# A change to a kernel

A Trainium2 kernel in Tile for eight cores. Each change is traced through the code before it is run; then its result is given, and at the end why.

## The inputs

From the reference program:

~~~python
D_MODEL = 2048
BATCH = 1
SEQ = 256
DEPTH = 1
CHUNK = 64
N_META = 16
EPS = 1e-6
D_SC = D_MODEL
SC_KERNEL = 3
MB_EXPAND = 2
D_INNER = MB_EXPAND * D_MODEL
MB_HEADDIM = 64
MB_HEADS = D_INNER // MB_HEADDIM
MB_GROUPS = 8
MB_STATE = 128
MB_CONV = 4
D_BC = MB_GROUPS * MB_STATE
D_XBC = D_INNER + 2 * D_BC
N_BRANCH = 2
D_FF = 5504
FFN_KERNEL = 3
IN_SIZES = (D_SC, D_SC, D_SC, D_INNER, D_XBC, MB_HEADS, N_BRANCH * D_MODEL)
D_IN_PROJ = 3 * D_SC + D_INNER + D_XBC + MB_HEADS + N_BRANCH * D_MODEL
kernel_name = "hybrid_shortconv_ssd_gated_block"
_drawn_inputs = setup_float32
def setup_float32(seed: int = 0) -> dict:
    key = jax.random.key(0)
    ks = jax.random.split(key, 24)
    f32 = jnp.float32
    nrm = lambda k, shape, s: jax.random.normal(k, shape, f32) * s
    x = nrm(ks[0], (BATCH, SEQ, D_MODEL), 1.0)
    meta_tokens = nrm(ks[1], (N_META, D_MODEL), 1.0)
    norm1_g = 1.0 + nrm(ks[2], (DEPTH, D_MODEL), 0.05)
    w_in = nrm(ks[3], (DEPTH, D_MODEL, D_IN_PROJ), D_MODEL ** -0.5)
    b_gate = nrm(ks[4], (DEPTH, N_BRANCH * D_MODEL), 0.1)
    sc_conv_w = nrm(ks[5], (DEPTH, SC_KERNEL, D_SC), SC_KERNEL ** -0.5)
    mb_conv_w = nrm(ks[6], (DEPTH, MB_CONV, D_XBC), MB_CONV ** -0.5)
    mb_conv_b = nrm(ks[7], (DEPTH, D_XBC), 0.01)
    dt0 = jnp.exp(jax.random.uniform(ks[8], (DEPTH, MB_HEADS), f32)
                  * (math.log(0.1) - math.log(0.001)) + math.log(0.001))
    dt_bias = dt0 + jnp.log(-jnp.expm1(-dt0))
    a_log = jnp.log(jax.random.uniform(ks[9], (DEPTH, MB_HEADS), f32, 1.0, 16.0))
    d_skip = 1.0 + nrm(ks[10], (DEPTH, MB_HEADS), 0.1)
    mb_norm_g = 1.0 + nrm(ks[11], (DEPTH, D_INNER), 0.05)
    w_a = nrm(ks[12], (DEPTH, D_SC, D_MODEL), D_SC ** -0.5)
    w_m = nrm(ks[13], (DEPTH, D_INNER, D_MODEL), D_INNER ** -0.5)
    w_o = nrm(ks[14], (DEPTH, D_MODEL, D_MODEL), D_MODEL ** -0.5)
    norm2_g = 1.0 + nrm(ks[15], (DEPTH, D_MODEL), 0.05)
    w_up = nrm(ks[16], (DEPTH, D_MODEL, 2 * D_FF), D_MODEL ** -0.5)
    ffn_conv_w = nrm(ks[17], (DEPTH, FFN_KERNEL, D_FF), FFN_KERNEL ** -0.5)
    ffn_conv_b = nrm(ks[18], (DEPTH, D_FF), 0.01)
    w_down = nrm(ks[19], (DEPTH, D_FF, D_MODEL), D_FF ** -0.5)
    normf_g = 1.0 + nrm(ks[20], (D_MODEL,), 0.05)
    return {"x": x, "meta_tokens": meta_tokens, "norm1_g": norm1_g, "w_in": w_in,
            "b_gate": b_gate, "sc_conv_w": sc_conv_w, "mb_conv_w": mb_conv_w,
            "mb_conv_b": mb_conv_b, "dt_bias": dt_bias, "a_log": a_log, "d_skip": d_skip,
            "mb_norm_g": mb_norm_g, "w_a": w_a, "w_m": w_m, "w_o": w_o, "norm2_g": norm2_g,
            "w_up": w_up, "ffn_conv_w": ffn_conv_w, "ffn_conv_b": ffn_conv_b,
            "w_down": w_down, "normf_g": normf_g}
def setup_float32(seed=0):
    import zlib
    import numpy as np
    out = dict(_drawn_inputs(seed))
    spreads = {}
    factors = {'mb_conv_b': 8.0, 'ffn_conv_b': 8.0}
    for name, (base, spread) in spreads.items():
        noise = np.random.default_rng([zlib.crc32(name.encode()), seed]).standard_normal(out[name].shape)
        drawn = base * np.exp(spread * noise) if base else spread * noise
        out[name] = __import__('jax').numpy.asarray(drawn.astype(out[name].dtype))
    for name, factor in factors.items():
        out[name] = (out[name] * factor).astype(out[name].dtype)
    return out
def setup_inputs():
    return {k: jnp.asarray(v).astype(jnp.bfloat16) for k, v in setup_float32(0).items()}
~~~

## The kernel

This version passes the check below. Parts that the changes do not touch are left out, as marked.

~~~python
from contextlib import ExitStack
import concourse.bass as bass
from concourse import mybir
from concourse.masks import make_identity
C8 = ("core_a", "core_b", "hbm")
BF = mybir.dt.bfloat16
F32 = mybir.dt.float32
I32 = mybir.dt.int32
AL = mybir.AluOpType
AF = mybir.ActivationFunctionType
GROUPS = [list(range(8))]
EPS = 1e-6
D = 2048
KT = 16
def input_shard_spec():
    return {
        "w_a": (None, None, C8),
        "w_m": (None, None, C8),
        "w_o": (None, C8, None),
        "w_down": (None, C8, None),
        "sc_conv_w": (None, None, C8),
        "ffn_conv_w": (None, None, C8),
# ... lines 23 to 28 left out
def kernel(tc, ins, outs):
    nc = tc.nc
    out = outs[0]
    V, S, P, T = nc.vector, nc.scalar, nc.gpsimd, nc.tensor
    es = ExitStack()
    with es:
        wp = es.enter_context(tc.sbuf_pool(name="wp", bufs=1))
        cp = es.enter_context(tc.sbuf_pool(name="cp", bufs=1))
        tp = es.enter_context(tc.sbuf_pool(name="tp", bufs=2))
        dp = es.enter_context(tc.tile_pool(name="dp", bufs=1, space=bass.MemoryType.DRAM))
        pp = es.enter_context(tc.psum_pool(name="pp", bufs=4))
        def acc():
            return pp.tile([128, 512], F32, name="acc", tag="acc", bufs=4)
        def tps(shape, dtype):
            return pp.tile(shape, dtype, name="tps", tag="tps", bufs=2)
        def tf(shape=(128, 288)):
            return tp.tile(list(shape), F32, name="tf", tag="tf", bufs=4)
        def tb(shape=(128, 288)):
            return tp.tile(list(shape), BF, name="tb", tag="tb", bufs=6)
        def yacc():
            return pp.tile([128, 512], F32, name="yps", tag="yps", bufs=2)
        def rsqrt(dst, x, t):
            V.tensor_scalar(dst.bitcast(I32), x.bitcast(I32), -0.5, 1597463007.0, AL.mult, AL.add)
            for _ in range(2):
                V.tensor_tensor(t, dst, dst, AL.mult)
                V.scalar_tensor_tensor(t, x, -0.5, t, AL.mult, AL.mult)
                V.scalar_tensor_tensor(dst, t, 1.5, dst, AL.add, AL.mult)
        def xchg(dst, src, stream, **kw):
            with tc.collective(replica_groups=GROUPS, shared_outs=[dst], sems=1, stream=stream) as cc:
                (recv,) = cc.sems
                inc = cc.remote_dma_broadcast_einops(dst, src, remote_sem=recv, **kw)
                cc.wait_inc(recv, inc, acquire=[dst])
        def bcast(dst, src, pat, stream):
            xchg(dst, src, stream, repeat=pat)
        def a2a(dst, src, pat, stream):
            xchg(dst, src, stream, rearrange=pat)
        def rsc(dst, src, stream, pat, **kw):
            with tc.collective(replica_groups=GROUPS, shared_outs=[dst], shared_ins=[src], sems=1, stream=stream) as cc:
                (recv,) = cc.sems
                inc = cc.remote_dma_broadcast_einops(dst, src, remote_sem=recv, reduce=pat, op=AL.add, **kw)
                cc.wait_inc(recv, inc, acquire=[dst], acquire_for_writing=[src])
        def kload(t, src, k0, k1, step):
            for q in range(k0, k1, step):
                nc.sync.dma_start(out=t[:, q:q + step, :], in_=src[:, q:q + step, :])
        def wtile(shape, name, off):
            return wp.tile(shape, BF, name=name, offset=off)
        EO = 93184
# ... lines 76 to 80 left out
        def xload(b):
            for h in range(2):
                nc.sync.dma_start(out=xt[:, b, h * 1024:(h + 1) * 1024],
                                  in_=ins["x"][0, b * 128:(b + 1) * 128, h * 1024:(h + 1) * 1024])
        xload(0)
        r1 = cp.tile([128, 128], BF, name="r1")
        r2 = cp.tile([128, 128], BF, name="r2")
        V.memset(r1[:], 0.0)
        g1r = cp.tile([16, 128], BF, name="g1r")
        S.dma_start(out=g1r[:], in_=ins["norm1_g"][0].rearrange("(k p) -> k p", p=128))
        ident = cp.tile([128, 128], BF, name="ident")
        make_identity(nc, ident[:])
        epst = cp.tile([128, 1], F32, name="epst")
        V.memset(epst[:], EPS)
        dum = cp.tile([128, 1], F32, name="dum")
        S.activation(dum[:], epst[:], AF.Sqrt)
        ones = cp.tile([128, 128], BF, name="ones")
# ... lines 98 to 110 left out
        d8 = cp.tile([8, 3], BF, name="d8")
# ... lines 112 to 118 left out
        def wload(name, off, n, col):
            t = wtile([128, 16, n], name, off)
            kload(t, wv[:, :, bass.ds(pid_s * n + col, n)], 0, 16, 4 if n == 256 else 8)
            return t
# ... lines 123 to 131 left out
        wc = wload("wc", 16384, 256, 2048)
        wh = wload("wh", 24576, 256, 4096)
        wb = wload("wb", 32768, 256, 0)
        wga = wload("wga", 68608, 256, 16448)
        wgm = wload("wgm", 76800, 256, 18496)
        ss = cp.tile([128, 24], F32, name="ss")
        rs = cp.tile([128, 4], F32, name="rs")
        xnT = wtile([128, 16, 272], "xnT", 136512)
        p1 = cp.tile([128, 58], F32, name="p1")
        V.memset(ss[:], 1.0)
        def sq_a(src, n, c, lo, hi):
            S.activation(sqa[0:n, lo:hi], src[:, lo:hi], AF.Square, accum_out=ss[0:n, c:c + 1])
        def sq_v(src, n, c, lo, hi):
            V.scalar_tensor_tensor(sqa[0:n, lo:hi], src[:, lo:hi], 1.0, src[:, lo:hi], AL.mult, AL.mult,
                                   accum_out=ss[0:n, c:c + 1])
        dgx = cp.tile([128, 2, 128], BF, name="dgx")
# ... lines 148 to 161 left out
        ET = mybir.EngineType
        d8f = cp.tile([8, 4], F32, name="d8f")
        def root_s(i, c):
            S.activation(rs[:, i:i + 1], ss[:, c + 4:c + 5], AF.Sqrt, bias=epst[:], scale=1.0 / D)
        def root_v(i):
            V.reciprocal(rs[:, i:i + 1], rs[:, i:i + 1])
        def xdiag(b):
            V.tensor_scalar(dgx[:, b, :], ident[:], rs[:, 2 * b:2 * b + 1], None, AL.mult)
        def dummies(n):
            for i in range(n):
                T.matmul(wdum[:, 0:128], ones[:], ones[:], start=True, stop=True)
        with tc.manual_schedule(engines={ET.PE, ET.Activation, ET.DVE}):
            sq_a(mt[:], 16, 8, 0, 1024)
            V.scalar_tensor_tensor(mq[:, 0:1024], mt[:, 1024:2048], 1.0, mt[:, 1024:2048], AL.mult, AL.mult,
                                   accum_out=ss[0:16, 9:10])
            pg1 = tps([128, 16], BF)
            T.transpose(pg1[:], g1r[:], ident[0:16, 0:16])
            V.tensor_copy(p1[:, 0:16], pg1[:])
            V.tensor_reduce(ss[:, 12:13], ss[:, 8:10], mybir.AxisListType.X, AL.add)
            sq_a(x0, 128, 0, 0, 576)
            sq_v(x0, 128, 1, 576, 1024)
# ... lines 183 to 186 left out
            dg = cp.tile([16, 16], BF, name="dg")
            V.tensor_scalar(dg[:], ident[0:16, 0:16], rs[0:16, 1:2], None, AL.mult)
            V.tensor_reduce(ss[:, 4:5], ss[:, 0:4], mybir.AxisListType.X, AL.add)
            dummies(22)
            pm = tps([128, 16, 16], F32)
            for k in range(16):
                T.matmul(pm[:, k, :], mt[:, k * 128:(k + 1) * 128], dg[:], start=True, stop=True)
            root_s(0, 0)
            root_v(0)
            dummies(4)
            xdiag(0)
            V.tensor_tensor(xnT[:, :, 0:16], pm[:], p1[:, 0:16].unsqueeze(2).to_broadcast([128, 16, 16]), AL.mult)
            xtrans(0)
            sq_a(x1, 128, 16, 0, 512)
            sq_v(x1, 128, 17, 512, 1024)
            sq_a(x1, 128, 18, 1024, 1536)
            sq_v(x1, 128, 19, 1536, 2048)
            V.tensor_reduce(ss[:, 20:21], ss[:, 16:20], mybir.AxisListType.X, AL.add)
            root_s(2, 16)
            root_v(2)
            xdiag(1)
            pxs = [acc() for _ in range(4)]
            def xs_part(lo, hi, k0, k1):
                for k in range(k0, k1):
                    for j in range(4):
                        T.matmul(pxs[j][:, lo:hi], wxs[:, k, j * 128:(j + 1) * 128], xnT[:, k, lo:hi],
                                 start=k == 0, stop=k == 15)
            xs_part(0, 144, 0, 11)
            xtrans(1)
            xs_part(0, 144, 11, 16)
            pdt = tps([128, 512], F32)
            for k in range(16):
                g = 32 * (k % 4)
                T.matmul(pdt[g:g + 8, 0:272], wdt[:, k, :], xnT[:, k, :], start=k < 4, stop=k >= 12,
                         tile_position=(0, g))
            pt = tps([128, 128], BF)
            T.transpose(pt[:], r1[:], ident[:])
            V.tensor_copy(p1[:, 16:46], pt[:, 0:30])
            V.tensor_copy(p1[:, 48:58], pt[:, 32:42])
            xs_part(144, 272, 0, 4)
            for j in range(4):
                for k in range(4, 16):
                    T.matmul(pxs[j][:, 144:272], wxs[:, k, j * 128:(j + 1) * 128], xnT[:, k, 144:272],
                             start=False, stop=k == 15)
            V.memset(d8f[:], 0.0)
            identf = cp.tile([8, 8], F32, name="identf")
            V.tensor_copy(identf[:], ident[0:8, 0:8])
            blk = cp.tile([128, 8, 16], F32, name="blk")
            sel8 = cp.tile([128, 8], BF, name="sel8")
            V.tensor_tensor(sel8[:], ident[:, 0:8], ident[:, 32:40], AL.add)
            V.tensor_tensor(sel8[:], sel8[:], ident[:, 64:72], AL.add)
            t16 = cp.tile([128, 16], F32, name="t16")
            V.tensor_reduce(t16[:], ident[:].rearrange("p (c i) -> p i c", i=16), mybir.AxisListType.X, AL.add)
            selc = cp.tile([128, 8, 128], BF, name="selc")
            P.memset(selc[:], 0.0)
# ... lines 242 to 245 left out
        spl = cp.tile([128, 272], BF, name="spl")
        P.memset(spl[:], 0.0)
        cmask = cp.tile([128, 272], BF, name="cmask")
        P.memset(cmask[:], 1.0)
        for o2, n in ((0, 128), (128, 128), (256, 16)):
            P.affine_select(out=cmask[:, o2:o2 + n], in_=cmask[:, o2:o2 + n], pattern=[[1, n]], compare_op=AL.is_ge, fill=0.0,
                            base=0, channel_multiplier=-1)
        sel = cp.tile([128, 8, 128], BF, name="sel")
        P.tensor_copy(sel[:], sel8[:].unsqueeze(2).to_broadcast([128, 8, 128]))
        xsT = cp.tile([128, 4, 272], BF, name="xsT")
        bct = cp.tile([128, 2, 272], BF, name="bct")
        def conv_silu(ps, dst, wi, wstep, bi):
            a = tf()
            S.activation(a[:, 0:272], ps, AF.Copy, scale=p1[:, wi + 3 * wstep:wi + 3 * wstep + 1])
            for k in (2, 1, 0):
                d = 3 - k
                V.scalar_tensor_tensor(a[:, d:272], ps[:, 0:272 - d], p1[:, wi + k * wstep:wi + k * wstep + 1], a[:, d:272],
                                       AL.mult, AL.add)
            S.activation(dst, a[:, 0:272], AF.Silu, bias=cbias[:, bi - 40:bi - 39])
        V.tensor_copy(d8f[:, 0:3], d8[:])
        S.activation(d8f[:, 3:4], d8f[:, 1:2], AF.Exp)
        dv = cp.tile([8, 272], F32, name="dv")
        du = cp.tile([8, 272], F32, name="du")
        dtT = cp.tile([8, 272], F32, name="dtT")
        acT = cp.tile([8, 272], F32, name="acT")
        one8 = cp.tile([8, 272], F32, name="one8")
        V.memset(one8[:], 1.0)
        V.tensor_scalar(dv[:], pdt[0:8, 0:272], d8f[:, 0:1], None, AL.add)
        for g in (32, 64, 96):
            V.tensor_tensor(dv[:], pdt[g:g + 8, 0:272], dv[:], AL.add)
        V.scalar_tensor_tensor(du[:], dv[:], -1.0, dv[:], AL.mult, AL.min)
        S.activation(du[:], du[:], AF.Exp)
        S.activation(du[:], du[:], AF.Ln, bias=1.0)
        cbias = cp.tile([128, 6], F32, name="cbias")
        S.activation(cbias[0:8, 0:6], du[:, 0:6], AF.Copy)
        S.activation(cbias[:], p1[:, 40:46], AF.Copy)
        V.scalar_tensor_tensor(dtT[:], dv[:], 0.0, du[:], AL.max, AL.add)
        V.tensor_scalar(dv[:], dtT[:], d8f[:, 3:4], -1.0, AL.mult, AL.mult)
        V.tensor_tensor_scan(acT[:], one8[:], dv[:], 0.0, AL.mult, AL.add)
        P.tensor_copy(spl[0:8, :], acT[:])
        P.tensor_tensor(du[:], acT[:], spl[0:8, :], AL.subtract)
        P.tensor_copy(spl[32:40, :], du[:])
        spm = cp.tile([8, 272], BF, name="spm")
# ... lines 289 to 291 left out
        P.tensor_copy(r2[0:1, 0:1], spl[64:65, 0:1])
        P.memset(r2[:], 0.0)
        P.dma_start(out=r2[0:16, :], in_=ins["norm2_g"][0].rearrange("(k p) -> k p", p=128))
        for i in range(2):
            P.dma_start(out=r2[16 + 2 * i:18 + 2 * i, :],
                        in_=ins["b_gate"][0, bass.ds(pid_g * 256 + 2048 * i, 256)].rearrange("(j p) -> j p", p=128))
        fw, fb = ins["ffn_conv_w"], ins["ffn_conv_b"]
        for k in range(3):
            P.dma_start(out=r2[24 + 6 * k:29 + 6 * k, :], in_=fw[0, k, 0:640].rearrange("(j p) -> j p", p=128))
            P.dma_start(out=r2[29 + 6 * k:30 + 6 * k, 0:48], in_=fw[0, k:k + 1, 640:688])
        P.dma_start(out=r2[42:47, :], in_=fb[0, 0:640].rearrange("(j p) -> j p", p=128))
        P.dma_start(out=r2[47:48, 0:48], in_=fb[0:1, 640:688])
        halo = dp.tile([8, 2, D], BF, name="halo")
        P.dma_start(out=halo[0], in_=ins["meta_tokens"][14:16, :])
        P.dma_start(out=halo[1:8], in_=ins["x"][0, 0:112, :].rearrange("(s i) d -> s i d", i=16)[:, 14:16, :])
        gfr = cp.tile([8, 256], BF, name="gfr")
        P.dma_start(out=gfr[:], in_=ins["normf_g"].rearrange("(c f) -> c f", c=8))
        gsel = cp.tile([8, 8, 16], BF, name="gsel")
        P.tensor_copy(gsel[:], ident[0:8, 0:8].unsqueeze(2).to_broadcast([8, 8, 16]))
        xrT = cp.tile([128, 2, 16, 18], BF, name="xrT")
        xrs = []
        for b in range(2):
            xr = wp.tile([18, D], BF, name="xr%d" % b, offset=119040 + 4608 * b)
            P.tensor_copy(xr[0:1, 0:1], spl[64:65, 0:1])
            if b == 0:
                P.dma_start(out=xr[0:2, :], in_=halo[bass.ds(pid_g, 1)].rearrange("o i d -> (o i) d"))
                P.dma_start(out=xr[2:18, :], in_=ins["x"][0, bass.ds(pid_g * 16, 16), :])
            else:
                P.dma_start(out=xr[:], in_=ins["x"][0, bass.ds(pid_g * 16 + 126, 18), :])
            xrs.append(xr)
        for j in range(4):
            conv_silu(pxs[j][:, 0:272], xsT[:, j, :], 16 + j, 4, 40 + j)
        def proj(w, c0, lo, hi=272, ps=None):
            ps = ps or acc()
            for k in range(16):
                T.matmul(ps[:, 0:hi - lo], w[:, k, c0:c0 + 128], xnT[:, k, lo:hi], start=k == 0, stop=k == 15)
            return ps
        def xdt_prep():
            xdt = cp.tile([128, 3, 512], BF, name="xdt")
            for c in range(3):
                n = 128 if c < 2 else 16
                pn = tps([128, 512], BF)
                for j in range(4):
                    T.transpose(pn[0:n, j * 128:(j + 1) * 128], xsT[:, j, c * 128:c * 128 + n], ident[:])
                V.tensor_tensor(xdt[0:n, c, :].rearrange("p (h q) -> p h q", q=64),
                                pn[0:n, :].rearrange("p (h q) -> p h q", q=64),
                                dts[c][0:n].unsqueeze(2).to_broadcast([n, 8, 64]), AL.mult)
            return xdt
        def prep():
            r8 = cp.tile([8, 64], F32, name="r8")
            V.memset(r8[:], 1.0)
            V.tensor_scalar(r8[:], r8[:], d8f[:, 2:3], None, AL.mult)
            pd8 = tps([64, 8], F32)
            T.transpose(pd8[:], r8[:], identf[:])
            dsk = cp.tile([128, 4], F32, name="dsk")
            for i in range(2):
                V.tensor_copy(dsk[64 * i:64 * i + 64, :], pd8[:].rearrange("p (j t) -> p t j", t=2)[:, i, :])
            sc = cp.tile([128, 6, 8], F32, name="sc")
            V.memset(sc[:], 0.0)
            pst = tps([128, 6, 8], F32)
            for i, src in enumerate((dtT, acT)):
                for c in range(2):
                    T.transpose(pst[:, 2 * i + c, :], src[:, c * 128:(c + 1) * 128], identf[:])
            pst2 = tps([16, 2, 8], F32)
            for i, src in enumerate((dtT, acT)):
                T.transpose(pst2[:, i, :], src[:, 256:272], identf[:])
            V.tensor_copy(sc[:, 0:4, :], pst[:, 0:4, :])
            V.tensor_copy(sc[0:16, 4:6, :], pst2[:])
            dts = [sc[:, 0, :], sc[:, 1, :], sc[:, 4, :]]
            nac = cp.tile([128, 6, 8], F32, name="nac")
            V.tensor_scalar(nac[:], sc[:], -1.0, None, AL.mult)
            nacs = [nac[:, 2, :], nac[:, 3, :], nac[:, 5, :]]
            return dts, nacs, dsk
        zz = cp.tile([128, 4, 258], BF, name="zz")
        with tc.manual_schedule(engines={ET.PE}):
            for i, w in enumerate((wB, wC)):
                ps = proj(w, 0, 0, ps=yacc())
                conv_silu(ps[:, 0:272], bct[:, i, :], 32 + 4 * i, 1, 44 + i)
                for j in range(2):
                    pz = proj(wz[i], j * 128, 14)
                    S.activation(zz[:, 2 * i + j, :], pz[:, 0:258], AF.Silu)
                    if (i, j) == (1, 0):
                        xdt = xdt_prep()
                if i == 0:
                    dts, nacs, dsk = prep()
        cbm = cp.tile([128, 432], BF, name="cbm")
        V.memset(cbm[:, 256:272], 0.0)
        pcb = tps([128, 512], F32)
        BT, CT = bct[:, 0, :], bct[:, 1, :]
        for c, (o2, n) in enumerate(((0, 128), (128, 128), (256, 16))):
            T.matmul(pcb[0:n, o2:o2 + n], BT[:, o2:o2 + n], CT[:, o2:o2 + n], start=True, stop=True)
        T.matmul(pcb[:, 272:416], BT[:, 0:128], CT[:, 128:272], start=True, stop=True)
        T.matmul(pcb[:, 416:432], BT[:, 128:256], CT[:, 256:272], start=True, stop=True)
        V.tensor_tensor(cbm[:, 0:256], pcb[:, 0:256], cmask[:, 0:256], AL.mult)
        V.tensor_tensor(cbm[0:16, 256:272], pcb[0:16, 256:272], cmask[0:16, 256:272], AL.mult)
        V.tensor_copy(cbm[:, 272:432], pcb[:, 272:432])
        y2 = cp.tile([128, 4, 258], BF, name="y2")
        yps, mms = {}, {}
        CH = ((0, 0, 128), (128, 128, 128), (256, 256, 16))
        YM = ((0, 0, 0, 128), (0, 272, 128, 144), (1, 128, 128, 128), (1, 416, 256, 16), (2, 256, 256, 16))
        for h in range(8):
            j, o = h // 2, 64 * (h % 2)
            if h % 2 == 0:
                yps[j] = yacc()
            yp = yps[j]
            pa = tps([128, 512], F32)
            ee = tp.tile([128, 432], BF, name="ee", bufs=3)
            sg = tp.tile([128, 272], F32, name="sg", bufs=3)
            T.matmul(pa[:, 0:272], sel[0:96, h, :], spl[0:96, :], start=True, stop=True)
            for c, (o2, t0, n) in enumerate(CH):
                V.tensor_scalar(sg[:, o2:o2 + n], pa[:, t0:t0 + n], nacs[c][:, h:h + 1], 0.0, AL.add, AL.min)
            S.activation(ee[:, 272:416], pa[:, 128:272], AF.Exp, bias=nacs[0][:, h:h + 1])
            S.activation(ee[:, 416:432], pa[:, 256:272], AF.Exp, bias=nacs[1][:, h:h + 1])
            S.activation(ee[:, 0:272], sg[:], AF.Exp)
            mm = tp.tile([128, 432], BF, name="mm", bufs=4)
            V.tensor_tensor(mm[:], ee[:], cbm[:], AL.mult)
            mms[h] = mm
            if h % 2 == 1:
                for i, (c, o2, t0, n) in enumerate(YM):
                    ns = 128 if c < 2 else 16
                    for g in (h - 1, h):
                        q = 64 * (g % 2)
                        T.matmul(yp[q:q + 64, t0:t0 + n], xdt[0:ns, c, 64 * g:64 * g + 64], mms[g][0:ns, o2:o2 + n],
                                 start=i < 2, stop=i in (0, 4))
                V.scalar_tensor_tensor(y2[:, j, :], xsT[:, j, 14:272], dsk[:, j:j + 1], yp[:, 14:272], AL.mult, AL.add)
        pss = acc()
        for j in range(4):
            V.tensor_tensor(y2[:, j, :], y2[:, j, :], zz[:, j, :], AL.mult)
            sq = tb()
            S.activation(sq[:, 0:258], y2[:, j, :], AF.Square)
            T.matmul(pss[:, 0:258], ones[:], sq[:, 0:258], start=j == 0, stop=j == 3)
        HV = ((0, 130), (130, 128))
        ym = [cp.tile([128, 4, HV[b][1]], BF, name="ym%d" % b) for b in range(2)]
        ymR = [wtile([128, 8, 4, HV[b][1]], "ymR%d" % b, EO + 8320 * b) for b in range(2)]
        ry = tf()
        S.activation(ry[:, 0:258], pss[:, 0:258], AF.Sqrt, bias=epst[:], scale=1.0 / 512.0)
        V.reciprocal(ry[:, 0:258], ry[:, 0:258])
        for b, (lo, n) in enumerate(HV):
            s = slice(lo, lo + n)
            for j in range(4):
                V.scalar_tensor_tensor(ym[b][:, j, :], y2[:, j, s], p1[:, 54 + j:55 + j], ry[:, s], AL.mult, AL.mult)
            bcast(ymR[b][:], ym[b][:], "R p a f -> S p R a f", "m%d" % b)
        ya = cp.tile([128, 2, 258], BF, name="ya")
        for j in range(2):
            pc = proj(wc, j * 128, 12)
            csb = tb()
            S.activation(csb[:, 0:260], pc[:, 0:260], AF.Copy)
            ph = proj(wh, j * 128, 12)
            u = tb()
            V.tensor_tensor(u[:, 0:260], ph[:, 0:260], csb[:, 0:260], AL.mult)
            cv = tf()
            V.tensor_scalar(cv[:, 0:258], u[:, 2:260], p1[:, 52 + j:53 + j], None, AL.mult)
            V.scalar_tensor_tensor(cv[:, 0:258], u[:, 1:259], p1[:, 50 + j:51 + j], cv[:, 0:258], AL.mult, AL.add)
            V.scalar_tensor_tensor(cv[:, 0:258], u[:, 0:258], p1[:, 48 + j:49 + j], cv[:, 0:258], AL.mult, AL.add)
            pb = proj(wb, j * 128, 14)
            V.tensor_tensor(ya[:, j, :], pb[:, 0:258], cv[:, 0:258], AL.mult)
        yaA = wtile([128, 8, 2, 258], "yaA", 128256)
        bcast(yaA[:], ya[:], "R p a f -> S p R a f", "a")
        wa = wtile([128, 16, 256], "wa", 44032)
        kload(wa, ins["w_a"][0].rearrange("(k p) c -> p k c", p=128), 0, 16, 4)
        wm = wtile([128, 32, 256], "wm", 52224)
        kload(wm, ins["w_m"][0].rearrange("(k p) c -> p k c", p=128), 0, 32, 4)
        wo = wtile([128, 2, D], "wo", 84992)
        for h in range(2):
            kload(wo[:, :, h * 1024:(h + 1) * 1024], ins["w_o"][0].rearrange("(k p) c -> p k c", p=128)[:, :, h * 1024:(h + 1) * 1024], 0, 2, 1)
        p2 = cp.tile([128, 48], F32, name="p2")
        pt2 = tps([128, 128], BF)
        T.transpose(pt2[:], r2[:], ident[:])
        V.tensor_copy(p2[:, 0:16], pt2[:, 0:16])
        V.tensor_copy(p2[:, 20:48], pt2[:, 20:48])
        V.tensor_scalar(p2[:, 16:20], pt2[:, 16:20], 0.5, None, AL.mult)
        wup = []
        wuv = ins["w_up"][0].rearrange("(k p) c -> p k c", p=128)
        def wup_load(q, dep):
            t = wtile([128, 4, 1376], "wup%d" % q, 11008 * q)
            for h in range(2):
                for i in range(2):
                    if dep is not None and (q > 0 or h == 1):
                        V.tensor_copy(t[0:1, 2 * h, 688 * i:688 * i + 1], dep)
                    nc.sync.dma_start(out=t[:, 2 * h:2 * h + 2, 688 * i:688 * i + 688],
                                      in_=wuv[:, 4 * q + 2 * h:4 * q + 2 * h + 2, bass.ds(pid_s * 688 + 5504 * i, 688)])
            wup.append(t)
        wup_load(0, ym[1][0:1, 0, 0:1])
        wup_load(1, ym[1][0:1, 0, 0:1])
        for b in range(2):
            pr = tps([128, 16, 18], BF)
            for k in range(16):
                T.transpose(pr[:, k, :], xrs[b][:, k * 128:(k + 1) * 128], ident[0:18, 0:18])
            S.activation(xrT[:, b], pr[:], AF.Copy)
        tg = cp.tile([128, 4, 258], BF, name="tg")
        t1 = cp.tile([128, 2, 258], F32, name="t1")
        mix = cp.tile([128, 2, 258], BF, name="mix")
        recv1 = [wtile([128, 8, 288] if b == 0 else [128, 288], "recv1%d" % b, 109824 + 4608 * b) for b in range(2)]
        part = [wtile([128, 8, 16, 18], "part%d" % b, 119040 + 4608 * b) for b in range(2)]
        every = [wtile([128, 8, 16, 18], "every%d" % b, (136512, 128256)[b]) for b in range(2)]
        wd = wtile([128, 6, D], "wd", 44032)
        def wd_load(b, dep):
            for m in range(3 * b, 3 * b + 3):
                n = 128 if m < 5 else 48
                V.tensor_copy(wd[0:1, m, 0:1], dep)
                if m < 5:
                    nc.sync.dma_start(out=wd[:, m, :], in_=ins["w_down"][0, 128 * m:128 * m + n, :])
                else:
                    V.tensor_copy(wd[64:65, m, 0:1], dep)
                    for i in range(2):
                        nc.sync.dma_start(
                            out=wd[64 * i:64 * i + n, m, :].rearrange("p (c t f) -> p c t f", t=2, f=512)[:, :, i, :],
                            in_=ins["w_down"][0, 640:688, :].rearrange("p (c t f) -> p c t f", t=2, f=512)[:, :, i, :])
        hres = cp.tile([128, 2, 256], BF, name="hres")
        gf = cp.tile([128, 256], BF, name="gf")
        pgf = tps([128, 256], F32)
        T.matmul(pgf[:], gsel[:].rearrange("p c i -> p (c i)"), gfr[:], start=True, stop=True)
        S.activation(gf[:], pgf[:], AF.Copy)
        def norm2(b):
            hft = tf()
            hf = hft[:].rearrange("p (d t) -> p d t", t=18)
            if b == 0:
                pr = yacc()
                for r in range(8):
                    T.matmul(pr[:, 0:288], ident[:], recv1[b][:, r, :], start=r == 0, stop=r == 7)
                pr = pr[:, 0:288]
            else:
                pr = recv1[b][:]
            V.tensor_tensor(hf, pr.rearrange("p (d t) -> p d t", t=18), xrT[:, b], AL.add)
            sq = tb()
            S.activation(sq[:], hft[:], AF.Square)
            hb = tb()
            V.tensor_copy(hb[:, 0:256].rearrange("p (j c i) -> p c j i", j=2, c=8),
                          hf.rearrange("p (c j) t -> p c j t", j=2)[:, :, :, 2:18])
            yield
            p18 = tps([128, 18], F32)
            for k in range(16):
                T.matmul(p18[:], ones[:], sq[:, 18 * k:18 * k + 18], start=k == 0, stop=k == 15)
            hgt = tf()
            hg = hgt[:].rearrange("p (d t) -> p d t", t=18)
            V.tensor_tensor(hg, hf, p2[:, 0:16].unsqueeze(2).to_broadcast([128, 16, 18]), AL.mult)
            n18 = tp.tile([128, 3, 18], F32, name="n18")
            V.tensor_scalar(n18[:, 0, :], p18[:], 1.0 / D, EPS, AL.mult, AL.add)
            if b == 0:
                S.activation(n18[:, 1, :], n18[:, 0, :], AF.Sqrt)
                V.reciprocal(n18[:, 1, :], n18[:, 1, :])
            else:
                rsqrt(n18[:, 1, :], n18[:, 0, :], n18[:, 2, :])
            xn2 = tb()
            x3 = xn2[:].rearrange("p (d t) -> p d t", t=18)
            V.tensor_tensor(x3, hg, n18[:, 1, :].unsqueeze(1).to_broadcast([128, 16, 18]), AL.mult)
            bcast(every[b][:], x3, "R p d t -> S p R d t", "e%d" % b)
            if b == 0:
                wup_load(3, x3[0:1, 0, 0:1])
            yield
            pz = tps([128, 256], BF)
            for j in range(2):
                T.transpose(pz[:, j * 128:(j + 1) * 128], hb[:, j * 128:(j + 1) * 128], ident[:])
            S.activation(hres[:, b, :], pz[:], AF.Copy)
            yield
        def gate(b, q):
            lo, n = HV[b]
            pg = proj((wga, wgm)[q // 2], (q % 2) * 128, 14 + lo, 14 + lo + n, yacc() if (b, q) == (1, 0) else None)
            S.activation(tg[:, q, lo:lo + n], pg[:, 0:n], AF.Tanh, bias=p2[:, 16 + q:17 + q], scale=0.5)
        n2 = [norm2(0), norm2(1)]
        with tc.manual_schedule(engines={ET.PE}):
            for q in range(4):
                gate(0, q)
            for b, (lo, n) in enumerate(HV):
                s = slice(lo, lo + n)
                if b == 1:
                    for q in range(1, 4):
                        gate(1, q)
                    S.activation(dum[:], tg[:, 3, 257:258], AF.Sqrt, bias=epst[:], scale=0.0)
                    next(n2[0])
                for j in range(2):
                    pa = acc()
                    for k in range(16):
                        T.matmul(pa[:, 0:n], wa[:, k, j * 128:(j + 1) * 128], yaA[:, k // 2, k % 2, s], start=k == 0, stop=k == 15)
                    V.scalar_tensor_tensor(t1[:, j, s], tg[:, j, s], 1.0, pa[:, 0:n], AL.add, AL.mult)
                if b == 1:
                    next(n2[0])
                for j in range(2):
                    pm_ = acc()
                    for k in range(32):
                        T.matmul(pm_[:, 0:n], wm[:, k, j * 128:(j + 1) * 128], ymR[b][:, k // 4, k % 4, :], start=k == 0, stop=k == 31)
                    tm = tf()
                    V.scalar_tensor_tensor(tm[:, 0:n], tg[:, 2 + j, s], 1.0, pm_[:, 0:n], AL.add, AL.mult)
                    V.tensor_tensor(mix[:, j, s], tm[:, 0:n], t1[:, j, s], AL.add)
                if b == 0:
                    gate(1, 0)
                else:
                    next(n2[0])
                GR = [(d0, min(3, 16 - d0)) for d0 in range(0, 16, 3)]
                phs = [acc() if gi < 4 else yacc() for gi in range(6)]
                def wom(gi, d, j):
                    o = 130 * (d - GR[gi][0])
                    T.matmul(phs[gi][:, o:o + 130], wo[:, j, d * 128:(d + 1) * 128], mix[:, j, 128 * b:128 * b + 130],
                             start=j == 0, stop=j == 1)
                for gi, (d0, nd) in enumerate(GR):
                    wom(gi, d0, 0)
                for gi, (d0, nd) in enumerate(GR):
                    wom(gi, d0, 1)
                    for d in range(d0 + 1, d0 + nd):
                        wom(gi, d, 0)
                        wom(gi, d, 1)
                for gi, (d0, nd) in enumerate(GR):
                    ph_ = phs[gi]
                    a0 = ph_[:, 0:130]
                    src = bass.AP(a0.tensor, a0.offset, [a0.ap[0], (16, 8), (130, nd), (1, 18)])
                    if gi % 2 == 0:
                        V.tensor_scalar(part[b][:, :, d0:d0 + nd, :], src, 0.5, None, AL.mult)
                    else:
                        S.activation(part[b][:, :, d0:d0 + nd, :], src, AF.Copy, scale=0.5)
                if b == 0:
                    wup_load(2, part[0][0:1, 0, 15, 0:1])
                if b == 0:
                    a2a(recv1[b][:], part[b][:].rearrange("p s d t -> p s (d t)"), "R p S f -> S p R f", "r%d" % b)
                else:
                    rsc(recv1[b][:], part[b][:].rearrange("p s d t -> p s (d t)"), "r%d" % b, "R p S f -> S p f")
        fin = [wtile([128, D], "fin%d" % b, EO + 4096 * b) for b in range(2)]
        recvF = [wtile([128, 8, 256] if b else [128, 256], "recvF%d" % b, EO + 8192 + 4096 * b) for b in range(2)]
        gath = [wtile([128, D], "gath%d" % b, 119040 + 4096 * b) for b in range(2)]
        act = [tp.tile([128, 6, 128], BF, name="act") for b in range(2)]
        cyc = [0]
        def facc():
            cyc[0] += 1
            return yacc() if cyc[0] % 3 == 0 else acc()
        def up(b, ms):
            for m in ms:
# ... lines 617 to 622 left out
                def mu(k):
                    T.matmul(puv, wup[k // 4][:, k % 4, m * 128:m * 128 + n], every[b][:, :, k, :], start=k == 0, stop=k == 15)
                def mv(k):
                    T.matmul(pvv, wup[k // 4][:, k % 4, 688 + m * 128:688 + m * 128 + n],
                             every[b][:, :, k, 2:18], start=k == 0, stop=k == 15)
# ... lines 628 to 650 left out
                if m == 5:
                    V.tensor_copy(act[b][64:64 + n, m, :], act[b][0:n, m, :])
        def dm(pf, b, c, m, start, stop, lo=0, hi=512):
            o, n = (64 * (c % 2), 48) if m == 5 else (0, 128)
            T.matmul(pf[:, 0:hi - lo], act[b][o:o + n, m, :], wd[o:o + n, m, c * 512 + lo:c * 512 + hi], start=start, stop=stop)
        def fx(b, c0, c1):
            lo, hi = 512 * c0, 512 * c1
            if b == 0:
                q = c0 // 2
                rsc(recvF[0][64 * q:64 * q + 64], fin[0][:, lo:hi], "f%d%d" % (b, c0),
                    "R (S i) (c f) -> S (c i) f", sizes={"i": 16, "f": 256})
            else:
                xchg(recvF[1][:, 2 * c0:2 * c1, :], fin[1][:, lo:hi], "f%d%d" % (b, c0),
                     rearrange="R (S i) (c f) -> S (R i) c f", sizes={"i": 16, "f": 256})
# ... lines 665 to 690 left out
        def final(b):
# ... lines 692 to 704 left out
            fss = tp.tile([128, 4], F32, name="fss")
# ... lines 706 to 725 left out
        with tc.manual_schedule(engines={ET.PE}):
# ... lines 727 to 745 left out
~~~

## The check

Each version is built for the chip and then run in the instruction-level simulator with its race detector on. The run must end, and the outputs must be finite and agree with the reference within bounds. A version can fail by a data race, a semaphore race, a deadlock, NaN or inf, wrong values, a read of memory that it has not written, or a refusal by the build. The simulator fills memory that was never written with NaN and refuses most reads of bytes that still belong to an earlier tile. Tile gives a tile its slot at its first write; tiles of one tag take their slots in the order in which the code first writes them, while other ready work may be reordered; a deadlock over slots is found when the kernel is built. The race detector takes semaphore waits and drains, with what follows from them, as order. Queue order serves between TensorE's matmuls and transposes, except in the row-tile case below; on another engine it does not order a compute instruction's write after an earlier compute instruction's read, whatever the distance. It also counts as data races, when nothing orders them, two engines on one PSUM bank and 32-partition quadrant, reads included; two matmuls from different row tiles of one tiling mode into one bank and quadrant; and two Pool instructions in which different Q7 cores both read or both write the same 16 partitions, the cores being counted from each operand's start partition. A wait on an engine's compute instruction covers its earlier compute instructions. Most reads of SBUF or PSUM bytes last written under another tensor's name are refused, padding included.

## Change 1, to the kernel above

~~~diff
--- before.py
+++ after.py
@@ -328,35 +328,33 @@
             return ps
         def xdt_prep():
             xdt = cp.tile([128, 3, 512], BF, name="xdt")
+            pn01, pn2 = tps([128, 2, 512], BF), tps([128, 512], BF)
             for c in range(3):
                 n = 128 if c < 2 else 16
-                pn = tps([128, 512], BF)
+                pn = pn01[:, c, :] if c < 2 else pn2[0:16]
                 for j in range(4):
-                    T.transpose(pn[0:n, j * 128:(j + 1) * 128], xsT[:, j, c * 128:c * 128 + n], ident[:])
-                V.tensor_tensor(xdt[0:n, c, :].rearrange("p (h q) -> p h q", q=64),
-                                pn[0:n, :].rearrange("p (h q) -> p h q", q=64),
+                    T.transpose(pn[:, j * 128:(j + 1) * 128], xsT[:, j, c * 128:c * 128 + n], ident[:])
+                V.tensor_tensor(xdt[0:n, c, :].rearrange("p (h q) -> p h q", q=64), pn.rearrange("p (h q) -> p h q", q=64),
                                 dts[c][0:n].unsqueeze(2).to_broadcast([n, 8, 64]), AL.mult)
             return xdt
         def prep():
             r8 = cp.tile([8, 64], F32, name="r8")
             V.memset(r8[:], 1.0)
             V.tensor_scalar(r8[:], r8[:], d8f[:, 2:3], None, AL.mult)
-            pd8 = tps([64, 8], F32)
-            T.transpose(pd8[:], r8[:], identf[:])
+            pst = tps([128, 64], F32)
+            pd8 = pst[0:64, 48:56]
+            T.transpose(pd8, r8[:], identf[:])
             dsk = cp.tile([128, 4], F32, name="dsk")
             for i in range(2):
-                V.tensor_copy(dsk[64 * i:64 * i + 64, :], pd8[:].rearrange("p (j t) -> p t j", t=2)[:, i, :])
+                V.tensor_copy(dsk[64 * i:64 * i + 64, :], pd8.rearrange("p (j t) -> p t j", t=2)[:, i, :])
             sc = cp.tile([128, 6, 8], F32, name="sc")
             V.memset(sc[:], 0.0)
-            pst = tps([128, 6, 8], F32)
             for i, src in enumerate((dtT, acT)):
                 for c in range(2):
-                    T.transpose(pst[:, 2 * i + c, :], src[:, c * 128:(c + 1) * 128], identf[:])
-            pst2 = tps([16, 2, 8], F32)
-            for i, src in enumerate((dtT, acT)):
-                T.transpose(pst2[:, i, :], src[:, 256:272], identf[:])
-            V.tensor_copy(sc[:, 0:4, :], pst[:, 0:4, :])
-            V.tensor_copy(sc[0:16, 4:6, :], pst2[:])
+                    T.transpose(pst[:, 8 * (2 * i + c):8 * (2 * i + c) + 8], src[:, c * 128:(c + 1) * 128], identf[:])
+                T.transpose(pst[0:16, 32 + 8 * i:40 + 8 * i], src[:, 256:272], identf[:])
+            V.tensor_copy(sc[:, 0:4, :], pst[:, 0:32].rearrange("p (c h) -> p c h", h=8))
+            V.tensor_copy(sc[0:16, 4:6, :], pst[0:16, 32:48].rearrange("p (c h) -> p c h", h=8))
             dts = [sc[:, 0, :], sc[:, 1, :], sc[:, 4, :]]
             nac = cp.tile([128, 6, 8], F32, name="nac")
             V.tensor_scalar(nac[:], sc[:], -1.0, None, AL.mult)
@@ -374,26 +372,38 @@
                         xdt = xdt_prep()
                 if i == 0:
                     dts, nacs, dsk = prep()
+        ya = cp.tile([128, 2, 258], BF, name="ya")
+        def projg(w, c0, lo):
+            ps = acc()
+            for k in range(16):
+                T.matmul(ps[:, 0:272 - lo], w[:, k, c0:c0 + 128], xnT[:, k, lo:272], start=k == 0, stop=k == 15)
+                yield
+            return ps
+        def sconv():
+            for j in range(2):
+                pc = yield from projg(wc, j * 128, 12)
+                csb = tb()
+                S.activation(csb[:, 0:260], pc[:, 0:260], AF.Copy)
+                ph = yield from projg(wh, j * 128, 12)
+                u = tb()
+                V.tensor_tensor(u[:, 0:260], ph[:, 0:260], csb[:, 0:260], AL.mult)
+                cv = tf()
+                S.activation(cv[:, 0:258], u[:, 2:260], AF.Copy, scale=p1[:, 52 + j:53 + j])
+                V.scalar_tensor_tensor(cv[:, 0:258], u[:, 1:259], p1[:, 50 + j:51 + j], cv[:, 0:258], AL.mult, AL.add)
+                V.scalar_tensor_tensor(cv[:, 0:258], u[:, 0:258], p1[:, 48 + j:49 + j], cv[:, 0:258], AL.mult, AL.add)
+                pb = yield from projg(wb, j * 128, 14)
+                V.tensor_tensor(ya[:, j, :], pb[:, 0:258], cv[:, 0:258], AL.mult)
+        scg = sconv()
+        def fill(n):
+            for _ in range(n):
+                next(scg, None)
         cbm = cp.tile([128, 432], BF, name="cbm")
         V.memset(cbm[:, 256:272], 0.0)
-        pcb = tps([128, 512], F32)
-        BT, CT = bct[:, 0, :], bct[:, 1, :]
-        for c, (o2, n) in enumerate(((0, 128), (128, 128), (256, 16))):
-            T.matmul(pcb[0:n, o2:o2 + n], BT[:, o2:o2 + n], CT[:, o2:o2 + n], start=True, stop=True)
-        T.matmul(pcb[:, 272:416], BT[:, 0:128], CT[:, 128:272], start=True, stop=True)
-        T.matmul(pcb[:, 416:432], BT[:, 128:256], CT[:, 256:272], start=True, stop=True)
-        V.tensor_tensor(cbm[:, 0:256], pcb[:, 0:256], cmask[:, 0:256], AL.mult)
-        V.tensor_tensor(cbm[0:16, 256:272], pcb[0:16, 256:272], cmask[0:16, 256:272], AL.mult)
-        V.tensor_copy(cbm[:, 272:432], pcb[:, 272:432])
         y2 = cp.tile([128, 4, 258], BF, name="y2")
-        yps, mms = {}, {}
+        mms = {}
         CH = ((0, 0, 128), (128, 128, 128), (256, 256, 16))
         YM = ((0, 0, 0, 128), (0, 272, 128, 144), (1, 128, 128, 128), (1, 416, 256, 16), (2, 256, 256, 16))
-        for h in range(8):
-            j, o = h // 2, 64 * (h % 2)
-            if h % 2 == 0:
-                yps[j] = yacc()
-            yp = yps[j]
+        def head(h):
             pa = tps([128, 512], F32)
             ee = tp.tile([128, 432], BF, name="ee", bufs=3)
             sg = tp.tile([128, 272], F32, name="sg", bufs=3)
@@ -406,45 +416,59 @@
             mm = tp.tile([128, 432], BF, name="mm", bufs=4)
             V.tensor_tensor(mm[:], ee[:], cbm[:], AL.mult)
             mms[h] = mm
-            if h % 2 == 1:
-                for i, (c, o2, t0, n) in enumerate(YM):
-                    ns = 128 if c < 2 else 16
-                    for g in (h - 1, h):
-                        q = 64 * (g % 2)
-                        T.matmul(yp[q:q + 64, t0:t0 + n], xdt[0:ns, c, 64 * g:64 * g + 64], mms[g][0:ns, o2:o2 + n],
-                                 start=i < 2, stop=i in (0, 4))
-                V.scalar_tensor_tensor(y2[:, j, :], xsT[:, j, 14:272], dsk[:, j:j + 1], yp[:, 14:272], AL.mult, AL.add)
-        pss = acc()
-        for j in range(4):
+        sqs = {}
+        def pair(j):
+            yp = yacc()
+            for i, (c, o2, t0, n) in enumerate(YM):
+                ns = 128 if c < 2 else 16
+                for g in (2 * j, 2 * j + 1):
+                    q = 64 * (g % 2)
+                    T.matmul(yp[q:q + 64, t0:t0 + n], xdt[0:ns, c, 64 * g:64 * g + 64], mms[g][0:ns, o2:o2 + n],
+                             start=i < 2, stop=i in (0, 4))
+            V.scalar_tensor_tensor(y2[:, j, :], xsT[:, j, 14:272], dsk[:, j:j + 1], yp[:, 14:272], AL.mult, AL.add)
             V.tensor_tensor(y2[:, j, :], y2[:, j, :], zz[:, j, :], AL.mult)
-            sq = tb()
-            S.activation(sq[:, 0:258], y2[:, j, :], AF.Square)
-            T.matmul(pss[:, 0:258], ones[:], sq[:, 0:258], start=j == 0, stop=j == 3)
+            sqs[j] = tb()
+            S.activation(sqs[j][:, 0:258], y2[:, j, :], AF.Square)
         HV = ((0, 130), (130, 128))
         ym = [cp.tile([128, 4, HV[b][1]], BF, name="ym%d" % b) for b in range(2)]
         ymR = [wtile([128, 8, 4, HV[b][1]], "ymR%d" % b, EO + 8320 * b) for b in range(2)]
-        ry = tf()
-        S.activation(ry[:, 0:258], pss[:, 0:258], AF.Sqrt, bias=epst[:], scale=1.0 / 512.0)
-        V.reciprocal(ry[:, 0:258], ry[:, 0:258])
-        for b, (lo, n) in enumerate(HV):
-            s = slice(lo, lo + n)
+        def gnorm():
+            pss = yacc()
             for j in range(4):
-                V.scalar_tensor_tensor(ym[b][:, j, :], y2[:, j, s], p1[:, 54 + j:55 + j], ry[:, s], AL.mult, AL.mult)
-            bcast(ymR[b][:], ym[b][:], "R p a f -> S p R a f", "m%d" % b)
-        ya = cp.tile([128, 2, 258], BF, name="ya")
-        for j in range(2):
-            pc = proj(wc, j * 128, 12)
-            csb = tb()
-            S.activation(csb[:, 0:260], pc[:, 0:260], AF.Copy)
-            ph = proj(wh, j * 128, 12)
-            u = tb()
-            V.tensor_tensor(u[:, 0:260], ph[:, 0:260], csb[:, 0:260], AL.mult)
-            cv = tf()
-            V.tensor_scalar(cv[:, 0:258], u[:, 2:260], p1[:, 52 + j:53 + j], None, AL.mult)
-            V.scalar_tensor_tensor(cv[:, 0:258], u[:, 1:259], p1[:, 50 + j:51 + j], cv[:, 0:258], AL.mult, AL.add)
-            V.scalar_tensor_tensor(cv[:, 0:258], u[:, 0:258], p1[:, 48 + j:49 + j], cv[:, 0:258], AL.mult, AL.add)
-            pb = proj(wb, j * 128, 14)
-            V.tensor_tensor(ya[:, j, :], pb[:, 0:258], cv[:, 0:258], AL.mult)
+                T.matmul(pss[:, 0:258], ones[:], sqs[j][:, 0:258], start=j == 0, stop=j == 3)
+            ry = tf()
+            S.activation(ry[:, 0:258], pss[:, 0:258], AF.Sqrt, bias=epst[:], scale=1.0 / 512.0)
+            V.reciprocal(ry[:, 0:258], ry[:, 0:258])
+            for b, (lo, n) in enumerate(HV):
+                s = slice(lo, lo + n)
+                for j in range(4):
+                    V.scalar_tensor_tensor(ym[b][:, j, :], y2[:, j, s], p1[:, 54 + j:55 + j], ry[:, s], AL.mult, AL.mult)
+                bcast(ymR[b][:], ym[b][:], "R p a f -> S p R a f", "m%d" % b)
+        with tc.manual_schedule(engines={ET.PE}):
+            fill(8)
+            head(0)
+            fill(4)
+            pcb = tps([128, 512], F32)
+            BT, CT = bct[:, 0, :], bct[:, 1, :]
+            for c, (o2, n) in enumerate(((0, 128), (128, 128), (256, 16))):
+                T.matmul(pcb[0:n, o2:o2 + n], BT[:, o2:o2 + n], CT[:, o2:o2 + n], start=True, stop=True)
+            T.matmul(pcb[:, 272:416], BT[:, 0:128], CT[:, 128:272], start=True, stop=True)
+            T.matmul(pcb[:, 416:432], BT[:, 128:256], CT[:, 256:272], start=True, stop=True)
+            V.tensor_tensor(cbm[:, 0:256], pcb[:, 0:256], cmask[:, 0:256], AL.mult)
+            V.tensor_tensor(cbm[0:16, 256:272], pcb[0:16, 256:272], cmask[0:16, 256:272], AL.mult)
+            V.tensor_copy(cbm[:, 272:432], pcb[:, 272:432])
+            fill(4)
+            head(1)
+            for h in range(2, 8):
+                fill(9)
+                head(h)
+                if h % 2 == 1:
+                    pair(h // 2 - 1)
+            fill(18)
+            pair(3)
+            fill(10)
+            gnorm()
+            fill(100)
         yaA = wtile([128, 8, 2, 258], "yaA", 128256)
         bcast(yaA[:], ya[:], "R p a f -> S p R a f", "a")
         wa = wtile([128, 16, 256], "wa", 44032)
~~~

### Trace

1. The hunks, in order.
 - `xdt_prep`: three `tps([128, 512], BF)` tiles become `pn01` ([128, 2, 512] BF) and `pn2`. Tag `tps` has 2 bufs.
 - `prep`: `pd8`, `pst` and `pst2` become slices of one `pst` [128, 64] F32.
 - The short convolution moves into a generator `sconv`, stepped by `fill`. It uses tags `acc`, `tb` and `tf`, and `ya` moves up. One `V.tensor_scalar` becomes an `S.activation` Copy.
 - The `pcb` block that fills `cbm` moves down. The head loop becomes `head(h)`, `pair(j)` and `gnorm()`. `pss` moves from `acc` to `yacc`, and squares are kept in `sqs`.
 - A new `tc.manual_schedule(engines={ET.PE})` block calls these in an explicit order.

2. `pn01` takes 2 x 512 x 2 = 2048 bytes per partition, exactly one 2 KiB bank, so no transpose crosses a bank. For c = 2, `pn = pn2[0:16]`; the four transposes write [16, 128] each, and the multiply reads `pn` over all 512 columns. Does the V read of `pn01[:, 0, :]` meet the c = 1 transposes in the same bank? Both are accesses of one tile in one bank, and Tile serialises same-bank pairs of two engines within a tensor. That rule, in traced order, puts the c = 1 transposes behind the c = 0 multiply, which needs only the c = 0 transposes and `dts` from the earlier `prep`. No cycle forms.

3. `pst` columns: 0:32 for four [128, 8] transposes, 32:48 on 16 partitions, 48:56 on 64 partitions. For i = 0, c = 0, 1 the columns are 0:8 and 8:16; for i = 1 they are 16:24 and 24:32. The small ones take 32:40 and 40:48. The reads are `pst[:, 0:32]`, `pst[0:16, 32:48]` and `pst[0:64, 48:56]`, all written in full. Could a later transpose's flag damage an earlier result? The Trainium skill's PSUM page says `first_mm` clears bits, not data, and nothing here accumulates. The `dsk` copies read `pd8` before the next transposes, ordered by the same-tile rule. Values stand.

4. `sconv` counts. Each `projg` yields 16 times, six projections make 96 yields, and the 97th `next` ends the generator; `next(scg, None)` then returns None harmlessly.
 - After `fill(8)`, `fill(4)`, `fill(4)`: 16 steps, the whole first `pc`.
 - h = 2: 25 steps, so `csb` is written at step 17. h = 3: 34, with `u` and `cv` at step 33. h = 5: 52, with `ya[:, 0]` at step 49. h = 7: 70, with the second `csb` at 65.
 - `fill(18)`: 88, with the second `u` and `cv` at 81. `fill(10)`: 98, with `ya[:, 1]` at 97.
 So `ya` is complete before `bcast(yaA[:], ya[:], ...)`. The new Copy with a [128, 1] scale is legal on the activation engine, which takes pointer scales.

5. Slots under the fixed PE order.
 - `tb`, first writes: csb0, u0, sqs0, sqs1, csb1, sqs2, u1, sqs3. With 6 slots, u1 takes csb0's and sqs3 takes u0's, and both are dead by then. `sqs` tiles wait for `gnorm`, after which nothing earlier is blocked.
 - `yacc`: pair 0 to 3, then `pss`; each is released by a V or S read depending on nothing later on PE.
 - `acc`: pc, ph, pb in turn with 4 bufs, each drained by S or V.
 - `mm`, 4 bufs: heads 0 to 3 fill them, `pair(0)` frees 0 and 1 before `head(4)`. The last trip has mm 4 to 7 with `pair(2)` after `head(7)`: mm6 and mm7 take slots 2 and 3, freed by `pair(1)` after `head(5)`.
 - `tps`: pa0, pcb, pa1, and so on. pa0 is released by the `sg` and `ee` reads, which need `nacs` only.
 No slot deadlock is found.

6. Order of `cbm` accesses. Before the schedule block the only write is `V.memset(cbm[:, 256:272], 0.0)`. The block begins `fill(8)`, then `head(0)`. That call runs the body through `V.tensor_tensor(mm[:], ee[:], cbm[:], AL.mult)`, which reads columns 0:432. The writes `V.tensor_tensor(cbm[:, 0:256], ...)` and `V.tensor_copy(cbm[:, 272:432], pcb[:, 272:432])` come afterwards, after the next `fill(4)`.
 Could the scheduler move the read behind those writes? Tile tracks read-after-write, write-after-read and write-after-write from the instructions as traced. The read is traced first, so the writes carry a write-after-read dependency on it and must follow it. The manual schedule names only PE, and no freedom on the vector engine reverses that dependency.
 Is there any other writer? `cbm` is a `cp` tile allocated just above, and no other printed line writes columns 0:256 or 272:432 before `head(0)`.

7. Consequence. `head(0)` reads 256 + 160 = 416 columns that nobody has written under the name `cbm`; only 16 columns of the 432 hold zeros. Those bytes are NaN by the fill rule if fresh, or belong to an earlier tile if not. `mms[0]` is then bad; `pair(0)` multiplies `mms[0]` rows into `yp[0:64]`, and so into `y2[:, 0, :]`, `sqs[0]`, `pss` and every `ym`. `head(1)` onward reads the finished `cbm`, so only head 0 is at fault, but that is enough.

8. Remaining places. `pair(j)` reads `mms[2j]` and `mms[2j + 1]`, both made by then, and `xdt`, complete from the earlier block. In `pair`, the g values sit at PSUM partitions 0:64 and 64:128, so the two groups occupy different quadrants; starts at i = 0 and 1 precede every accumulation, and the i = 1 start's cleared bits affect only columns 0:128, already complete. `ry` and the exchanges keep their data order. These close.

9. Weighing. The build meets no slot cycle or illegal operand in the printed lines. The first certain fault is `head(0)` reading `cbm` before the block that fills it, on every schedule. It is a read of never-written memory; if the simulator lets the read through, the same fault shows as NaN from `mm` onward. The forecast is the unwritten read, with NaN as the alternative form.

Verdict before the run: it reads memory that it has not written, or goes out of bounds (chance of passing: 3 in 100).

### Result

The version read memory that it had not written, or went out of bounds.

~~~text
concourse.bass_interp.WorkerFailure: Worker process crashed during simulation: 1 (exit code 1), 2 (exit code 1), 3 (exit code 1), 4 (exit code 1), 5 (exit code 1), 6 (exit code 1), 7 (exit code 1), 8 (exit code 1)
Worker 1 raised RuntimeError: Attempt to read data for sbuf tensor cbm_784 (id: 71) accessed memory that's partially uninitialized
(The other workers' errors are in this exception's `raised`, and on stderr.)
~~~

## Trying a fix

Step 6 found it: the partly uninitialized `cbm_784` is the `cbm` that `head(0)` multiplies by `ee`. Only its memset columns are written then. The repair must put the three `pcb` reads that fill `cbm` ahead of `head(0)`; moving that call keeps the interleaving and every fill total.

~~~diff
--- before.py
+++ after.py
@@ -446,7 +446,5 @@
                 bcast(ymR[b][:], ym[b][:], "R p a f -> S p R a f", "m%d" % b)
         with tc.manual_schedule(engines={ET.PE}):
-            fill(8)
-            head(0)
-            fill(4)
+            fill(12)
             pcb = tps([128, 512], F32)
             BT, CT = bct[:, 0, :], bct[:, 1, :]
@@ -458,4 +456,5 @@
             V.tensor_tensor(cbm[0:16, 256:272], pcb[0:16, 256:272], cmask[0:16, 256:272], AL.mult)
             V.tensor_copy(cbm[:, 272:432], pcb[:, 272:432])
+            head(0)
             fill(4)
             head(1)
~~~

All 432 columns of `cbm` are written in the order of the code before the first multiply reads them. Still 16 steps of `sconv` precede h = 2, so `ya` ends as before. The `tps` order becomes `pcb`, pa0, pa1; `pcb` is freed by three vector reads that need only `cmask` and the matmuls. The remaining risk is a second fault in the reordered slots or collectives, hidden until now, and it looks small. Chance of passing: 86 in 100.

The patched version passed the check.

The pass confirms that with `cbm` filled first the kernel runs clean in the simulator; the patched version was not run on a chip. The patch cures the fault. "Keeps the interleaving and every fill total" is too broad: `head(0)` now follows 12 `sconv` steps, not 8, and none separates it from `pcb`. Nor must all of `head(0)` move: only its last multiply reads `cbm`. What is given up is that early start of head 0.

## Why change 1 failed

Tile takes dependencies from the order in which the instructions are traced, so a read traced before a write is held ahead of it, not after it; this rule is the language's. Before the change the `pcb` block stood ahead of the head loop, so every head read a filled tile. A chip would be harmed too, though not run: head 0's product would use stale SBUF bytes, which flow through `pair(0)` into `pss` and `ym`.

The trace in hindsight. The trace's forecast was right. Steps 6 and 7 decided it and hold.

The first-write order in step 5, csb0, u0, sqs0, sqs1, csb1, sqs2, u1, sqs3, follows from the step counts of step 4, and `pair(1)` after `head(5)` does free the two slots that mm6 and mm7 take. The first run reached the simulation, so the build had found no slot deadlock; which slot each tile took is not shown. The patched version runs the same 16 `fill` steps before the loop over h, so its pass agrees with these counts, though it writes `pcb` before pa0.

To carry over. When straight-line code is cut into functions and called in a new order, check for each tile a moved call reads, here `cbm`, that every write that a read in it needs is traced before that read, in the call or ahead of it.
